# A change to a kernel

A Trainium2 kernel in raw Bass. Each change is traced through the code before it is run; then its result is given, and at the end why.

## The inputs

From the reference program:

~~~python
D_MODEL = 1024
BATCH = 1
SEQ = 512
DEPTH = 2
HEAD_DIM = 64
MLA_HEADS = 6
MLA_NOPE = 64
MLA_ROPE = 32
MLA_V = 64
MLA_Q_LORA = 256
MLA_KV_LORA = 128
NSA_HEADS = 6
NSA_KV_HEADS = 2
NSA_GROUP = NSA_HEADS // NSA_KV_HEADS
NSA_BRANCHES = 3
CMP_LEN = 32
CMP_STRIDE = 16
CMP_HIDDEN = 128
SEL_LEN = 64
SEL_TOPK = 16
WINDOW = 512
SB_HEADS = 4
D_MIX = MLA_HEADS * MLA_V + NSA_HEADS * HEAD_DIM + SB_HEADS * HEAD_DIM
D_FF = 2816
ROPE_THETA = 500000.0
PARTIAL_ROT = HEAD_DIM // 4
Q_BLOCK = 128
EPS = 1e-6
NEG_INF = -1e30
FORCE_SCORE = 1e4
NSA_KV_W = NSA_KV_HEADS * HEAD_DIM
IN_WIDTHS = (MLA_Q_LORA, MLA_KV_LORA, MLA_ROPE,
             NSA_HEADS * HEAD_DIM,
             NSA_KV_W, NSA_KV_W, NSA_KV_W, NSA_KV_W, NSA_KV_W, NSA_KV_W,
             NSA_HEADS * NSA_BRANCHES,
             SB_HEADS * HEAD_DIM, SB_HEADS * HEAD_DIM, SB_HEADS * HEAD_DIM)
D_IN = sum(IN_WIDTHS)
DEPTH_2 = 1
CHUNK = 128
GM_GROUPS = 8
GM_GROUP_DIM = 64
WINDOW_2 = 128
Q_HEADS = 8
def setup_inputs(seed=0):
    out = dict(first_inputs(seed))
    for name, value in second_inputs(seed + 1).items():
        if name != "x":
            out[name + "_2"] = value
    return out
def setup_inputs(seed=0):
    import zlib
    import numpy as np
    out = dict(_drawn_inputs(seed))
    spreads = {}
    factors = {'mla_q_norm': 5.514,
     'mla_kv_norm': 4.479,
     'nsa_gate_bias': 4.326,
     'nsa_cmp_pos_k': 8.0,
     'ffn2_norm': 2.926,
     'attn_norm_g_2': 3.288,
     'gm_v_norm_g_2': 6.896,
     'gm_b_spatial_2': 6.128,
     'attn_sinks_2': 61.112,
     'ffn_norm_g_2': 2.679,
     'router_group_b_2': 3.308,
     'router_expert_b_2': 32.913}
    for name, (base, spread) in spreads.items():
        noise = np.random.default_rng([zlib.crc32(name.encode()), seed]).standard_normal(out[name].shape)
        drawn = base * np.exp(spread * noise) if base else spread * noise
        out[name] = __import__('jax').numpy.asarray(drawn.astype(out[name].dtype))
    for name, factor in factors.items():
        out[name] = (out[name] * factor).astype(out[name].dtype)
    return out
~~~

## The kernel

This version passes the check below. Parts that the changes do not touch are left out, as marked.

~~~python
from contextlib import ExitStack
import numpy as np
import concourse.bass as bass
from concourse import mybir
ALU = mybir.AluOpType
ACT = mybir.ActivationFunctionType
AX = mybir.AxisListType
F32 = mybir.dt.float32
F32R = mybir.dt.float32r
P = 128
S = 512
D = 1024
# ... lines 13 to 32 left out
def constant_table():
# ... lines 34 to 83 left out
    put("tok_ids", np.stack([tok, tok + S * np.arange(2)[None, :, None]], axis=3).reshape(P, -1) + 1)
# ... lines 85 to 146 left out
NX = 16
# ... lines 148 to 157 left out
def build(nc, a, out):
    with ExitStack() as ctx:
        def sb(name, shape):
            return ctx.enter_context(nc.sbuf_tensor(name, shape, F32))
        def sem(name):
            return ctx.enter_context(nc.semaphore(name))
# ... lines 164 to 188 left out
        probs_T = sb("probs_T", [P, 2, S])
# ... lines 190 to 213 left out
        ids_f = sb("ids_f", [P, 2 * NX])
# ... lines 215 to 221 left out
        slot_ids = ctx.enter_context(nc.sbuf_tensor("slot_ids", [P, NX, 2], mybir.dt.int32))
# ... lines 223 to 262 left out
        ws_n = probs_T[:, :, :].rearrange("p a (b c) -> p (a b) c", c=P)
# ... lines 264 to 271 left out
        y_slot = [probs_T, et]
# ... lines 273 to 277 left out
        sums = probs_T[:, 0, :]
# ... lines 279 to 283 left out
        route_sq = [probs[:, c, :] for c in range(3)] + [probs_T[:, c, :] for c in range(2)]
# ... lines 285 to 346 left out
        acc_full = sem("acc_full")
        acc_free = [sem(f"acc_free{i}") for i in range(2)]
        x_final = sem("x_final")
        squared = sem("squared")
# ... lines 351 to 372 left out
        o_hi_ready = sem("o_hi_ready")
        o_split = sem("o_split")
        out_hi_ready = sem("out_hi_ready")
        out_split = sem("out_split")
        gate_held = sem("gate_held")
        gelu_pre = sem("gelu_pre")
        gelu_exp = sem("gelu_exp")
        hidc_full = sem("hidc_full")
        hidc_ready = sem("hidc_ready")
        s_full = sem("s_full")
        max_ready = sem("max_ready")
        exp_ready = sem("exp_ready")
        p_ready = sem("p_ready")
        t_full = sem("t_full")
        pt_ready = sem("pt_ready")
        pv_done = sem("pv_done")
        z_full = sem("z_full")
        log_ready = sem("log_ready")
        sp_ready = sem("sp_ready")
        suffix_full = sem("suffix_full")
        a_exp = sem("a_exp")
        a_ready = sem("a_ready")
        eps_ready = sem("eps_ready")
        rel_full = sem("rel_full")
        xt_full = sem("xt_full")
        turned = sem("turned")
        g2_pre = sem("g2_pre")
        g2_exp = sem("g2_exp")
        ln_pre = sem("ln_pre")
        ln_rstd = sem("ln_rstd")
        vn_ready = sem("vn_ready")
        ws_loaded = sem("ws_loaded")
        gv_loaded = sem("gv_loaded")
        ws_ready = sem("ws_ready")
        relrow_ready = sem("relrow_ready")
        rel_stored = sem("rel_stored")
        bias_loaded = sem("bias_loaded")
        merged_ready = sem("merged_ready")
        sec_hi_ready = sem("sec_hi_ready")
        sec_split = sem("sec_split")
        swa_free = [sem(f"swa_free{i}") for i in range(2)]
        ab_ready = sem("ab_ready")
        ab_hi_ready = sem("ab_hi_ready")
        ab_split = sem("ab_split")
        merged_hi_ready = sem("merged_hi_ready")
        merged_split = sem("merged_split")
        route_pre = sem("route_pre")
        route_exp = sem("route_exp")
        logit_ready = sem("logit_ready")
        counts_full = sem("counts_full")
        member_ready = sem("member_ready")
        passes_ready = sem("passes_ready")
        htok_full = sem("htok_full")
        htok_ready = sem("htok_ready")
# ... lines 427 to 432 stand in the diff
        xe_hi_ready = sem("xe_hi_ready")
        xe_lo_ready = sem("xe_lo_ready")
        ids_held = sem("ids_held")
        slot_loaded = [sem(f"slot_loaded{q}") for q in range(2)]
        x_loaded_w = {t: [sem(f"x{t}_loaded{j}") for j in range(2)] for t in "gud"}
        x_hi_ready = {t: sem(f"x{t}_hi_ready") for t in "gud"}
        x_lo_ready = {t: sem(f"x{t}_lo_ready") for t in "gud"}
        x_used = {t: sem(f"x{t}_used") for t in "gud"}
        slot_turned = sem("slot_turned")
        mine_hi_ready = sem("mine_hi_ready")
        mine_ready = sem("mine_ready")
        xsig_ready = sem("xsig_ready")
        xhid_ready = sem("xhid_ready")
        xhid_turned = sem("xhid_turned")
        xhid_hi_ready = sem("xhid_hi_ready")
        xhid_split = sem("xhid_split")
        yslot_ready = sem("yslot_ready")
        yslot_stored = [sem(f"yslot_stored{q}") for q in range(2)]
        all_stored = sem("all_stored")
        x_turned = sem("x_turned")
        xtok_ready = sem("xtok_ready")
        y_got_b = [sem(f"y_got{b}") for b in range(TB)]
        gfin_loaded = sem("gfin_loaded")
        fin_pre = sem("fin_pre")
        fin_rstd = sem("fin_rstd")
        y_ready = sem("y_ready")
        y_stored = sem("y_stored")
        def at(l, per_layer, n):
            return l * per_layer + n
        B1, BM, B2 = 0, T_FF, T_FF + T_MIX
        F1, FM, F2 = 0, T_FF, T_FF + T_MIX - NHD
        TG = 4 * NSL
        def full_at(l, base, n):
            return at(l, TLF, base + n + 1)
        def mix_full(l, n):
            return full_at(l, FM, n if n <= T_LIN else n - NHD)
        def free_at(l, base, n):
            return at(l, TL // 2, base // 2 + n // 2 + 1)
        def gu_at(l, base, n):
            return at(l, TG, base + n + 1)
        def slices_at(l, ph, n):
            return at(l, 2 * NSL, ph * NSL + n + 1)
        def dmajor(name, p=P):
            return a[name].rearrange("l (c p) f -> l p c f", p=p)
        w_gate = [dmajor("ffn1_w_gate"), dmajor("ffn2_w_gate")]
        w_up = [dmajor("ffn1_w_up"), dmajor("ffn2_w_up")]
        w_down = [dmajor("ffn1_w_down"), dmajor("ffn2_w_down")]
        w_in, w_out = dmajor("w_in"), dmajor("w_out")
        w_uq, w_ukv = dmajor("mla_w_uq"), dmajor("mla_w_ukv")
        x_tok = a["x"].rearrange("a (b p) d -> p (a b) d", p=P)
        y_tok = out.rearrange("a (b p) d -> p (a b) d", p=P)
        x_in = o_T[:, :, :].rearrange("p a b -> p (a b)").rearrange("p (b d) -> p b d", d=D)
        w_in2, w_out2 = dmajor("w_in_2")[0], dmajor("w_out_2")[0]
        w_pa, w_pb = dmajor("w_proj_a_2")[0], dmajor("w_proj_b_2")[0]
# ... lines 487 to 492 left out
        SECOND = ([("u", 0), ("u", 256), ("q", 0), ("v", 0), ("v", 256), ("q", 256), ("kv", 0)]
                  + [("gate", c) for c in range(0, 2048, 256)]
                  + [("pa", 0), ("pa", 512), ("pb", 0), ("pb", 512)]
                  + [("wo", c) for c in range(0, 1024, 256)])
        SEC_DMAS = [4 if n == "q" else 1 for n, _ in SECOND]
        NSEC = len(SECOND)
        SEC_T = ([("wst", b, None) for b in range(2)]
# ... lines 500 to 505 left out
                 + [("pa", c, 15 + c // 4) for c in range(8)]
                 + [("pb", c, 17 + c // 4) for c in range(8)]
                 + [("wo", c, 19 + c // 2) for c in range(8)]
# ... lines 509 to 511 left out
        T2 = {(n, i): j for j, (n, i, _) in enumerate(SEC_T)}
# ... lines 513 to 516 left out
        def _(sp):
# ... lines 518 to 554 left out
            def ffn(l, ph):
                def load(s, sl, ap):
                    if not isinstance(sl, int) or sl > 0 or ph == 0:
                        sp.wait_ge(w_split[s], slices_at(l, ph, sl))
                    else:
                        sp.wait_ge(acc_full, mix_full(l, W_DONE[s]))
                    sp.dma_start(s3(s, KC, FS) if s < 2 else s3(2, 2, D), ap).then_inc(w_loaded[s], 16)
                def up(sl, par):
                    load(0, sl, w_gate[ph][l][:, :, bass.ds(sl * FS, FS)])
                    load(1, sl, w_up[ph][l][:, :, bass.ds(sl * FS, FS)])
                    if l == 0 and ph == 0 and isinstance(sl, int) and sl == 0:
                        params()
                def down(sl, par, last):
                    load(2, sl, w_down[ph][l][:, bass.ds(sl * 2, 2), :])
                run_slices(sp, NSL, up, down)
            def mix_loads(l):
# ... lines 571 to 573 left out
                for n in range(NLM):
# ... lines 575 to 577 left out
                    else:
                        if n - 3 < N_SPLIT:
                            sp.wait_ge(mix_w_split, at(l, N_SPLIT, n - 2))
                        else:
                            sp.wait_ge(acc_full, mix_full(l, LAST_TICKET[n - 3] + 1))
# ... lines 583 to 636 left out
            for n, (name, c0) in enumerate(SECOND):
# ... lines 638 to 643 left out
                else:
                    sp.wait_ge(acc_full, full_at(L, 0, LAST2[n - 3] + 1))
# ... lines 646 to 651 left out
                elif name in ("pa", "pb"):
                    sp.dma_start(s3(s, 4, 512), (w_pa if name == "pa" else w_pb)[:, :, c0:c0 + 512]
                                 ).then_inc(w_loaded[s], 16)
                elif name == "wo":
# ... lines 656 to 660 left out
            sp.wait_ge(acc_full, full_at(L, 0, T2["wo", KC - 1] + 1))
# ... lines 662 to 705 left out
        L = DEPTH
# ... lines 707 to 765 left out
        def _(pe):
# ... lines 767 to 783 left out
            def slices(l, ph):
# ... lines 785 to 815 left out
                def down(sl, par, last):
# ... lines 817 to 820 left out
                    for c in range(KC):
# ... lines 822 to 828 left out
                        m.then_inc(acc_full, 1)
# ... lines 830 to 862 left out
            def attend(l, per, u0, n_units, info, s_done, fr, fbase, head0):
# ... lines 864 to 878 left out
                def values(n):
# ... lines 880 to 885 left out
                    for j, v in enumerate(u["v"]):
                        m = mm(acc[t % 2][u["out"], u["blk"]], v[0:w, :], probs_T[0:w, n % 2, j * P:(j + 1) * P],
# ... lines 888 to 900 left out
            def mix(l):
# ... lines 902 to 915 left out
                for n, (name, i, ld, who) in enumerate(MIX):
# ... lines 917 to 991 left out
                    m.then_inc(acc_full, 1)
# ... lines 993 to 1018 left out
                def sb_values(h):
# ... lines 1020 to 1025 left out
                    m.then_inc(acc_full, 1)
                def out_first(c):
# ... lines 1028 to 1039 left out
                    m.then_inc(acc_full, 1)
                def out_second(c):
                    ld = Q_LOAD
                    ps = acc_wait(l, BM, OUT_T["q", c])
                    linear(ps, ld % 3, D, c * P, P, o_T[:, 6:8, :], 2).then_inc(acc_full, 1)
# ... lines 1045 to 1072 left out
            pe.sem_inc(acc_full, 1)
# ... lines 1074 to 1125 left out
            def linear2(n, name, i, ld, kcs=range(KC), ready=None):
# ... lines 1127 to 1130 left out
                if kcs[-1] == KC - 1:
                    m.then_inc(acc_full, 1)
            def spatial(i):
                n = T2["sv", i]
# ... lines 1135 to 1144 left out
                m.then_inc(acc_full, 1)
            def sliding_and_gates():
# ... lines 1147 to 1161 left out
                def values(n):
# ... lines 1163 to 1167 left out
                    for j, v in enumerate(u["v"]):
                        m = mm(score[2 + t % 2][u["out"], u["blk"]], v, probs_T[:, n % 2, j * P:(j + 1) * P],
                               start=j == 0, stop=j == len(u["v"]) - 1, skip_group_check=True)
                    m.then_inc(pv_done, 1)
                taken(pe, L, 0, T2["vtok", 0])
                taken(pe, L, 0, T2["k", 0])
                def half_gate(m):
                    g = m // 2
                    linear2(T2["gate", g], "gate", g, 7 + g // 2, range(4 * (m % 2), 4 * (m % 2) + 4))
# ... lines 1177 to 1192 left out
            for n, (name, i, ld) in enumerate(SEC_T):
# ... lines 1194 to 1233 left out
                elif name in ("pa", "pb"):
                    c0 = 0 if name == "pa" else 4
# ... lines 1236 to 1239 left out
                elif name == "wo":
# ... lines 1241 to 1263 left out
                m.then_inc(acc_full, 1)
# ... lines 1265 to 1350 left out
        def _(act):
# ... lines 1352 to 1357 left out
            def split_mix(l, n):
                dmas = NSL + sum(MIX_DMAS[n % 3:n + 1:3])
                act.wait_ge(w_loaded[n % 3], at(l, 16 * SLOT_DMAS[n % 3], 16 * dmas))
                if n >= 2:
                    act.wait_ge(acc_full, mix_full(l, LAST_TICKET[n - 2] + 1))
                w = LOAD_COLS[n]
                fn(mix_w[n % 2][0][:, 0:w], slot[n % 3][:, 0:w], ACT.Copy).then_inc(mix_w_hi_ready, 1)
            def split_second(n):
                s = n % 3
                act.wait_ge(w_loaded[s], 16 * (L * SLOT_DMAS[s] + sum(SEC_DMAS[s:n + 1:3])))
                if n >= 3:
                    act.wait_ge(acc_full, full_at(L, 0, LAST2[n - 2] + 1))
# ... lines 1370 to 1395 left out
            def enter(k, sq, hi, first_gate=None):
                for c in range(KC):
# ... lines 1398 to 1400 left out
                    fn(hi[:, c, :], x_T[:, c, :], ACT.Copy, scale=gains[:, bass.ds(k, 1), c:c + 1][:, 0, :]
# ... lines 1402 to 1408 left out
            def slices(l, ph):
                gub, fb = ph * 2 * NSL, (F1, F2)[ph]
                def step(sl):
# ... lines 1412 to 1416 left out
                    if later:
                        if not isinstance(sl, int) or sl >= 2:
                            act.wait_ge(acc_full, full_at(l, fb, (sl - 1) * KC))
# ... lines 1420 to 1432 left out
            def attend(l, per, u0, n_units, info, fr, fbase, head0, dest, sink):
# ... lines 1434 to 1446 left out
                def evac_turn(n):
# ... lines 1448 to 1452 left out
                    fn(probs_T[0:r, n % 2, 0:w], turn[n % 2][0:r, 0:w], ACT.Copy).then_inc(pt_ready, 1)
# ... lines 1454 to 1472 left out
            def mix(l):
                split_mix(l, 1)
                row_scale(l * 3 + 1)
                for n, (name, i, ld, who) in enumerate(MIX):
                    if who == "act":
                        act.wait_ge(acc_full, mix_full(l, n + 1))
# ... lines 1479 to 1515 left out
                def split_out(j):
                    ld = P_LOAD[j]
                    act.wait_ge(w_loaded[ld % 3], at(l, 16 * SLOT_DMAS[ld % 3], 16 * (NSL + sum(MIX_DMAS[ld % 3:ld + 1:3]))))
                    if j >= 2:
                        act.wait_ge(acc_full, mix_full(l, OUT_T["p", 2 * j - 3] + 1))
# ... lines 1521 to 1533 left out
                def shares(h):
                    act.wait_ge(suffix_full, at(l, SB_HEADS, h + 1))
                    if h >= 2:
                        act.wait_ge(acc_full, mix_full(l, OUT_T["sb", h - 2] + 1))
# ... lines 1538 to 1540 left out
                def sb_out(h):
                    t = OUT_T["sb", h]
                    act.wait_ge(acc_full, mix_full(l, t + 1))
# ... lines 1544 to 1585 left out
            def sliding_and_gates():
# ... lines 1587 to 1595 left out
                def evac_turn(n):
# ... lines 1597 to 1600 left out
                    fn(probs_T[:, n % 2, 0:w], turn[n % 2][:, 0:w], ACT.Copy).then_inc(pt_ready, 1)
# ... lines 1602 to 1608 left out
                def gate_out(g):
                    n = T2["gate", g]
                    act.wait_ge(acc_full, full_at(L, 0, n + 1))
                    if g == 8:
                        taken(act, L, 0, T2["sv", 2])
                        taken(act, L, 0, T2["sv", 3])
                    fn((sig_a if g < 8 else sig_b)[:, g % 8, :], acc[n % 2][:, :], ACT.Tanh, scale=0.5
                       ).then_inc(acc_free[n % 2], 1)
                    if g % 2 == 1:
                        split_second(7 + g // 2 + 2)
                exps(0)
                exps(1)
                for n in range(NSW):
                    if n + 2 < NSW:
                        exps(n + 2)
                    evac_turn(n)
                    if n % 2 == 1:
                        gate_out(n // 2)
                    if n == SV_STEP:
                        for c in range(4):
                            act.wait_ge(ab_ready, 4)
                            fn(ab_hi[c], ab_T[:, c, :], ACT.Copy).then_inc(ab_hi_ready, 1)
                    if n >= 1:
                        head_out(n - 1)
                head_out(NSW - 1)
                act.drain()
                for c in range(4, 8):
                    fn(ab_hi[c], ab_T[:, c, :], ACT.Copy).then_inc(ab_hi_ready, 1)
            TANH_AT = {("q", 0): (0,), ("q", 1): (1,), ("v", 0): (2,), ("v", 1): (3,), ("v", 2): (4, 5), ("v", 3): (6, 7)}
            for n, (name, i, ld) in enumerate(SEC_T):
                if (name, i) == ("gate", 0):
                    sliding_and_gates()
                if name in ("v", "q", "k", "vtok"):
                    act.wait_ge(acc_full, full_at(L, 0, n + 1))
                    ps = acc[n % 2][:, :]
                    if name == "v":
                        b, hf = i % 2, i // 2
                        m = fn(vtok[:, 2 * b:2 * b + 2, hf * 256:(hf + 1) * 256],
                               ps.rearrange("p (a b) -> p a b", b=256), ACT.Copy, scale=0.5)
                    elif name == "q":
                        m = fn(q2[:, i, :], ps, ACT.Copy, scale=HD ** -0.5)
                    elif name == "k":
                        m = fn(k2, ps, ACT.Copy)
                    elif name == "vtok":
                        m = fn(v2.rearrange("p a b -> p (a b)"), ps, ACT.Copy)
                    m.then_inc(acc_free[n % 2], 1)
                if ld is not None and name != "gate" and LAST2[ld] == n and 3 < ld + 2 < NSEC:
                    split_second(ld + 2)
                for j in TANH_AT.get((name, i), ()):
                    gelu_tanh(j)
                if name == "k":
                    act.wait_ge(ssq_full, 3 * L + 2)
                    fn(rstd[:, :], turn[0][:, :], ACT.Ln, scale=1.0 / D, bias=eps[:, :])
                    act.wait_ge(ln_pre, 1)
                    fn(lnst[:, 2, :], lnst[:, 1, :], ACT.Ln, scale=1.0 / 512, bias=eps[:, :])
                    act.drain()
                    fn(rstd[:, :], rstd[:, :], ACT.Exp, scale=-0.5).then_inc(rstd_ready, 1)
                    fn(lnst[:, 3, :], lnst[:, 2, :], ACT.Exp, scale=-0.5).then_inc(ln_rstd, 1)
                if name == "pb":
                    act.wait_ge(merged_ready, i + 1)
                    fn(merged_hi[:, i, :], sig_a[:, i, :], ACT.Copy).then_inc(merged_hi_ready, 1)
                if name == "route":
                    k = 3 * L + 2
                    for c in range(KC):
                        act.wait_ge(x_final, k * KC + c + 1)
                        fn(route_sq[c], x_T[:, c, :], ACT.Square).then_inc(squared, 1)
                        fn(h_T[:, c, :], x_T[:, c, :], ACT.Copy, scale=gains[:, k, c:c + 1]).then_inc(h_ready, 1)
                    row_scale(k)
                    act.wait_ge(rstd_turned, L + 1)
                    fn(rstd_T[:, :], turn[1][:, :].rearrange("p (b t) -> p b t", t=P)[:, :, 0], ACT.Copy
                       ).then_inc(rstd_T_ready, 1)
                    act.drain()
                    for j in range(2 * TB):
                        act.wait_ge(htok_full, j + 1)
                        fn(h_tok[:, j // 2, (j % 2) * S:(j % 2 + 1) * S], turn[j % 2][:, :], ACT.Copy,
                           scale=rstd_T[:, j // 2:j // 2 + 1]).then_inc(htok_ready, 1)
                        if j % 2 == 1:
                            act.wait_ge(htok_ready, j + 1)
                            act.dma_start(h_dram[(j // 2) * P:(j // 2 + 1) * P, :], h_tok[:, j // 2, :]
                                          ).then_inc(h_stored, 16)
            def split_x(t, n):
                for j in range(2):
                    act.wait_ge(x_loaded_w[t][j], n * 16 + 16)
                    fn(x_hi[t][j][:, :], x_raw[t][j], ACT.Copy).then_inc(x_hi_ready[t], 1)
            def mine_out(n, q):
                act.wait_ge(slot_turned, n + 1)
                for t in range(2):
                    fn(mine_hi[q][:, 4 * t:4 * t + 4, :], turn[t][:, :].rearrange("p (c t) -> p c t", t=P), ACT.Copy
                       ).then_inc(mine_hi_ready, 1)
            def hidden_out(n):
                act.wait_ge(xhid_turned, n + 1)
                fn(xhid_hi[:, :, :], turn[0][:, :].rearrange("p (c t) -> p c t", t=P), ACT.Copy).then_inc(xhid_hi_ready, 1)
            def slots_out(n, q, fresh=False):
                act.wait_ge(x_used["d"], n * 2 + 4)
                if not fresh:
                    act.wait_ge(yslot_stored[q], n * 8 - 8 * q)
                for t in range(2):
                    m = fn(y_slot[q][:, t, :], acc[t][:, :], ACT.Copy)
                m.then_inc(yslot_ready, 1)
            def step(n, q, first=False, last=None, fresh=False):
                if not first:
                    split_x("d", n - 1)
                act.wait_ge(x_used["g"], n * 2 + 4)
                if not first:
                    act.wait_ge(xhid_ready, n)
                fn(sig, score[q][:, :], ACT.Tanh, scale=0.5).then_inc(xsig_ready, 1)
                if not first:
                    hidden_out(n - 1)
                if last is None:
                    split_x("g", n + 1)
                    mine_out(n + 1, 1 - q)
                    split_x("u", n + 1)
                else:
                    for j in range(2):
                        act.wait_ge(xe_loaded[j], last * 16 + 16)
                        fn(x_hi["g"][j][:, :], x_raw["g"][j], ACT.Copy).then_inc(xe_hi_ready, 1)
                if not first:
                    slots_out(n - 1, 1 - q, fresh)
            split_x("g", 0)
            split_x("u", 0)
# ... lines 1729 to 1766 left out
        def _(dve):
# ... lines 1768 to 1782 left out
            def low(l, nth, c):
                hi, lo = mix_h if nth == 1 else (h_hi, h_lo)
                dve.wait_ge(h_hi_ready, at(l, 3 * KC, nth * KC + c + 1))
                V.scalar_tensor_tensor(lo[:, c, :], x_T[:, c, :], gains[:, bass.ds(l * 3 + nth, 1), c:c + 1][:, 0, :],
# ... lines 1787 to 1813 left out
            def slices(l, ph):
# ... lines 1815 to 1842 left out
                def down(sl, last=False, chunks=range(KC)):
                    for c in chunks:
                        dve.wait_ge(acc_full, full_at(l, base, sl * KC + c + 1))
# ... lines 1846 to 1947 left out
            def mix(l):
# ... lines 1949 to 1966 left out
                for n, (name, i, ld, who) in enumerate(MIX):
                    ps = acc[n % 2]
                    if who == "dve":
                        dve.drain()
                        dve.wait_ge(acc_full, mix_full(l, n + 1))
# ... lines 1972 to 1978 left out
                    if name == "gate":
                        V.tensor_tensor(gates[:, :, :], ps[:, 0:72].rearrange("p (b g) -> p b g", g=18),
                                        gbias[:, bass.ds(l, 1), :].broadcast_to([P, TB, 18]), ALU.add
# ... lines 1982 to 1990 left out
                        for c in range(3):
                            m = V.scalar_tensor_tensor(lora[:, c, :], lora[:, c, :],
                                                       lgains[:, bass.ds(l, 1), c:c + 1][:, 0, :],
# ... lines 1994 to 2040 left out
                def add_out(part, c):
                    t = OUT_T[part, c]
                    dve.wait_ge(acc_full, mix_full(l, t + 1))
# ... lines 2044 to 2071 left out
                    dve.drain().then_inc(x_final, 1)
                    if c >= 1:
                        low(l, 2, c - 1)
                    if c in (4, 5):
                        split_weights(l, 1, 0, 0, half=c - 4)
                low(l, 2, KC - 1)
                add_squares(l * 3 + 2, ffn_sq, KC - 1)
            def first_max(x, top, hit, desc, n, best, out_):
                V.tensor_reduce(rx[:, 12, :, top:top + 1], x, AX.X, ALU.max)
                dve.drain()
                V.tensor_tensor(hit, x, rx[:, 12, :, top:top + 1].broadcast_to([P, TB, n]), ALU.is_equal)
                dve.drain()
                V.tensor_tensor(hit, hit, cst(desc).unsqueeze(1).broadcast_to([P, TB, n]), ALU.mult)
                dve.drain()
                V.tensor_reduce(rx[:, 12, :, best:best + 1], hit, AX.X, ALU.max)
                dve.drain()
                V.tensor_tensor(out_, hit, rx[:, 12, :, best:best + 1].broadcast_to([P, TB, n]), ALU.is_equal)
                dve.drain()
            def route(n, ps):
                V.tensor_tensor(lg[:, :, :], ps[:, 0:80].rearrange("p (b g) -> p b g", g=20),
                                rb[:, :].unsqueeze(1).broadcast_to([P, TB, 20]), ALU.add
                                ).then_inc(acc_free[n % 2], 1)
                dve.drain()
                gl = lg[:, :, 0:4]
                first_max(gl, 0, rx[:, 2, :, 0:4], "desc4", 4, 1, rx[:, 3, :, 0:4])
                V.tensor_tensor(rx[:, 0, :, 0:4], gl, rx[:, 12, :, 0:1].broadcast_to([P, TB, 4]), ALU.subtract
                                ).then_inc(route_pre, 1)
                V.tensor_scalar(rx[:, 4, :, 0:4], rx[:, 3, :, 0:4], -NEG, NEG, ALU.mult, ALU.add)
                dve.drain()
                V.tensor_tensor(rx[:, 5, :, :].rearrange("p b (g e) -> p b g e", e=4),
                                lg[:, :, 4:20].rearrange("p b (g e) -> p b g e", e=4),
                                rx[:, 4, :, 0:4].unsqueeze(3).broadcast_to([P, TB, 4, 4]), ALU.add)
                dve.drain()
                first_max(rx[:, 5, :, :], 2, rx[:, 6, :, :], "desc16", 16, 3, rx[:, 7, :, :])
                V.tensor_scalar(rx[:, 8, :, :], rx[:, 7, :, :], NEG, None, ALU.mult)
                dve.drain()
                V.tensor_tensor(rx[:, 8, :, :], rx[:, 8, :, :], rx[:, 5, :, :], ALU.add)
                dve.drain()
                first_max(rx[:, 8, :, :], 4, rx[:, 6, :, :], "desc16", 16, 5, rx[:, 9, :, :])
                V.tensor_tensor(member[:, :, :], rx[:, 7, :, :], rx[:, 9, :, :], ALU.add).then_inc(member_ready, 1)
                V.tensor_tensor(rx[:, 10, :, 0:1], rx[:, 12, :, 4:5], rx[:, 12, :, 2:3], ALU.subtract
                                ).then_inc(route_pre, 1)
                tok = cst("tok_ids").rearrange("p (k b t) -> p k b t", k=2, t=2)
                for k in range(2):
                    V.tensor_tensor(id_vals[:, TB * k:TB * k + TB, :].rearrange("p b (e t) -> p b e t", t=2),
                                    rx[:, 7 + 2 * k, :, :].unsqueeze(3).broadcast_to([P, TB, NX, 2]),
                                    tok[:, k].unsqueeze(2).broadcast_to([P, TB, NX, 2]), ALU.mult)
            def route_weights():
                dve.wait_ge(route_exp, 1)
                V.tensor_reduce(rx[:, 12, :, 6:7], rx[:, 1, :, 0:4], AX.X, ALU.add)
                dve.wait_ge(route_exp, 2)
                V.tensor_scalar(rx[:, 12, :, 7:8], rx[:, 11, :, 0:1], 1.0, None, ALU.add)
                dve.drain()
                V.tensor_tensor(rx[:, 12, :, 7:8], rx[:, 12, :, 7:8], rx[:, 12, :, 6:7], ALU.mult)
                dve.drain()
# ... lines 2127 to 2132 stand in the diff
            V.memset(eps[:, :], EPS).then_inc(eps_ready, 1)
            for c in range(KC):
                dve.wait_ge(xt_full, c + 1)
                V.tensor_copy(x_T[:, c, :], turn[c % 2][:, :]).then_inc(x_final, 1)
                dve.drain()
            for l in range(DEPTH):
                if l == 0:
                    for c in range(KC):
                        low(l, 0, c)
                        if c == 0:
                            split_weights(l, 0, 0, 0)
                else:
                    low(l, 0, KC - 1)
                add_squares(l * 3, ffn_sq, KC - 1)
                slices(l, 0)
                mix(l)
                slices(l, 1)
            def turned_weights(i):
                n = T2["wst", i]
                dve.wait_ge(acc_full, full_at(L, 0, n + 1))
                V.tensor_tensor(ws_T[:, 4 * i:4 * i + 4, :], acc[n % 2][:, :].rearrange("p (g t) -> p g t", t=P),
                                cst("tril").unsqueeze(1).broadcast_to([P, 4, P]), ALU.mult
                                ).then_inc(acc_free[n % 2], 1)
            def evac_u(i):
                n = T2["u", i]
                dve.wait_ge(acc_full, full_at(L, 0, n + 1))
                V.scalar_tensor_tensor(u_T[:, i, :], acc[n % 2][:, :], 0.5, rt[:, :], ALU.mult, ALU.mult
                                       ).then_inc(acc_free[n % 2], 1)
            def norm_both():
                def scaled(chunks):
                    for c in chunks:
                        V.scalar_tensor_tensor(h_T[:, c, :], x_T[:, c, :], g_both[:, 1, c:c + 1],
                                               rt[:, :], ALU.mult, ALU.mult).then_inc(h_ready, 1)
                        if c >= 1:
                            low(c - 1)
                def low(c):
                    dve.drain()
                    dve.wait_ge(h_hi_ready, 3 * KC * L + KC + c + 1)
                    V.tensor_tensor(mix_h[1][:, c, :], h_T[:, c, :], mix_h[0][:, c, :], ALU.subtract).then_inc(h_split, 1)
                def add(cs):
                    out = gated2[0]
                    for c in cs:
                        dve.drain()
                        m = V.tensor_tensor(out, h_T[:, 0, :] if c == 1 else out, h_T[:, c, :], ALU.add)
                    return m
                low_both(KC - 1)
                for i in range(2):
                    turned_weights(i)
                for c in range(1, KC - 1):
                    dve.wait_ge(squared, (3 * L + 1) * KC + c + 1)
                    m = V.tensor_tensor(o_T[:, 0, :], o_T[:, 0, :], o_T[:, c, :], ALU.add)
                    dve.drain()
                m.then_inc(summed, 1)
                split_second(1)
# ... lines 2187 to 2247 left out
            def sliding_and_gates():
# ... lines 2249 to 2275 left out
                for n in range(NSW):
# ... lines 2277 to 2284 left out
                    if n == SV_STEP:
                        for i in range(4):
                            t = T2["sv", i]
                            dve.wait_ge(acc_full, full_at(L, 0, t + 1))
# ... lines 2289 to 2299 left out
            def gelu_at(j):
                taken(dve, L, 0, T2["u", j] if j < 4 else T2["v", 2 + (j - 4) // 2])
# ... lines 2302 to 2306 left out
            for n, (name, i, ld) in enumerate(SEC_T):
                ps = acc[n % 2]
                if (name, i) == ("gate", 0):
                    sliding_and_gates()
                    taken(dve, L, 0, T2["gate", 14])
                    taken(dve, L, 0, T2["gate", 15])
                if name in ("pa", "pb", "wo", "routet"):
                    dve.wait_ge(acc_full, full_at(L, 0, n + 1))
                if name == "pa":
# ... lines 2316 to 2320 left out
                                           ).then_inc(acc_free[n % 2], 1)
                    dve.drain()
                    V.tensor_tensor(sig_a[:, i, :], sig_a[:, i, :], gv, ALU.add).then_inc(merged_ready, 1)
                    if i >= 1:
                        merged_low(i - 1)
                for part, j in GELU2.get((name, i), ()):
                    part(j)
                if (name, i) == ("q", 2):
                    center()
                if ld is not None and name != "gate" and LAST2[ld] == n and 3 < ld + 2 < NSEC:
                    split_second(ld + 2)
                if (name, i) == ("pb", 7):
                    merged_low(7)
                if name == "wo":
                    V.scalar_tensor_tensor(x_T[:, i, :], ps[:, :], 0.5, x_T[:, i, :], ALU.mult, ALU.add
                                           ).then_inc(acc_free[n % 2], 1)
                    dve.drain().then_inc(x_final, 1)
                    if i >= 2:
                        dve.wait_ge(squared, (3 * L + 2) * KC + i)
                        m = V.tensor_tensor(route_sq[0], route_sq[0], route_sq[i - 1], ALU.add)
                        if i == KC - 1:
                            m.then_inc(summed, 1)
                elif name == "route":
                    dve.wait_ge(rstd_ready, 3 * L + 3)
                    dve.wait_ge(acc_full, full_at(L, 0, n + 1))
                    V.tensor_tensor(logit_T, ps[0:20, :], rstd[0:20, :], ALU.mult).then_inc(acc_free[n % 2], 1)
                    dve.drain().then_inc(logit_ready, 1)
                elif name == "routet":
                    route(n, ps)
                elif name == "rank":
                    dve.wait_ge(counts_full, 1)
                    V.tensor_reduce(row_of[:, 0, :], score[3][:, 64:128].rearrange("p (b e) -> p e b", e=16), AX.X, ALU.add)
                    dve.drain()
                    V.tensor_reduce(passes[:, 0:1], row_of[:, 0, :], AX.X, ALU.max)
                    dve.drain()
                    V.tensor_scalar(passes[:, 1:2], passes[:, 0:1], float(P), 1.0, ALU.is_gt, ALU.add)
                    for j in range(2, TB):
                        dve.drain()
                        V.scalar_tensor_tensor(passes[:, 1:2], passes[:, 0:1], float(j * P), passes[:, 1:2],
                                               ALU.is_gt, ALU.add)
                    dve.drain()
                    V.tensor_copy(n_passes[:, :], passes[:, 1:2]).then_inc(passes_ready, 1)
                    dve.wait_ge(acc_full, full_at(L, 0, n + 1))
                    for k in range(2):
                        m = V.tensor_tensor(rx[:, 2 + k, :, :], ps[:, 0:64].rearrange("p (b e) -> p b e", e=16),
                                            rx[:, 7 + 2 * k, :, :], ALU.mult)
                    m.then_inc(acc_free[n % 2], 1)
                    dve.drain()
                    for k in range(2):
                        V.tensor_reduce(rank[:, k, :], rx[:, 2 + k, :, :], AX.X, ALU.add)
                    dve.drain()
            def slot_onehots(ps_):
                for j in range(2 * TB):
                    V.tensor_scalar(onehot[:, j, :], cst("iota"), rank[:, j // TB, j % TB:j % TB + 1], None,
                                    ALU.is_equal).then_inc(onehot_ready, 1)
# ... lines 2376 to 2381 stand in the diff
                dve.drain()
                V.tensor_copy(slot_ids.rearrange("p e t -> p (e t)"), ids_f[:, :]).then_inc(ids_ready, 1)
                V.tensor_scalar(rank[:, :, :], rank[:, :, :], -float(P), None, ALU.add)
            def split_x(t, n, chunks=(0, 1)):
                for j in chunks:
                    dve.wait_ge(x_hi_ready[t], n * 2 + j + 1)
                    V.tensor_tensor(x_lo[t][j][:, :], x_raw[t][j], x_hi[t][j][:, :], ALU.subtract
                                    ).then_inc(x_lo_ready[t], 1)
            def mine_split(n, q):
                for t in range(2):
                    dve.wait_ge(mine_hi_ready, n * 2 + t + 1)
                    m = V.tensor_tensor(mine_lo[q][:, 4 * t:4 * t + 4, :], turn[t][:, :].rearrange("p (c t) -> p c t", t=P),
                                        mine_hi[q][:, 4 * t:4 * t + 4, :], ALU.subtract)
                m.then_inc(mine_ready, 1)
            def hidden_split(n):
                dve.wait_ge(xhid_hi_ready, n + 1)
                V.tensor_tensor(xhid_lo[:, :, :], turn[0][:, :].rearrange("p (c t) -> p c t", t=P), xhid_hi[:, :, :],
                                ALU.subtract).then_inc(xhid_split, 1)
            def step(n, q, first=False, last=None):
                if not first:
                    split_x("d", n - 1)
                    hidden_split(n - 1)
                if last is None:
                    split_x("g", n + 1, (0,))
                    mine_split(n + 1, 1 - q)
                    split_x("g", n + 1, (1,))
                dve.wait_ge(xsig_ready, n + 1)
                V.scalar_tensor_tensor(xhid, sig, 1.0, score[q][:, :], ALU.add, ALU.mult)
                dve.drain()
                dve.wait_ge(x_used["u"], n * 2 + 4)
                V.scalar_tensor_tensor(xhid, xhid, 0.5, score[2 + q][:, :], ALU.mult, ALU.mult).then_inc(xhid_ready, 1)
                if last is None:
                    split_x("u", n + 1)
                else:
                    for j in range(2):
                        dve.wait_ge(xe_hi_ready, last * 2 + j + 1)
                        V.tensor_tensor(x_lo["g"][j][:, :], x_raw["g"][j], x_hi["g"][j][:, :], ALU.subtract
                                        ).then_inc(xe_lo_ready, 1)
            slot_onehots(0)
            split_x("g", 0, (0,))
            slot_numbers(0)
            split_x("g", 0, (1,))
            split_x("u", 0)
            route_weights()
            dve.drain()
            n_p = dve.value_load(n_passes[0:1, 0:1], min_val=1, max_val=TB)
            def x_pass(n0, ps_):
                mine_split(n0, 0)
                step(n0, 0, first=True)
                with dve.Fori(0, NX // 2 - 1) as i:
                    n1 = dve.snap(n0 + i * 2)
                    step(n1 + 1, 1)
                    step(n1 + 2, 0)
                step(n0 + (NX - 1), 1, last=ps_)
                hidden_split(n0 + (NX - 1))
            x_pass(0, 0)
            with dve.If(n_p > 1):
                with dve.Fori(1, n_p) as ps_:
                    n0 = dve.snap(ps_ * NX)
                    slot_onehots(ps_)
                    slot_numbers(ps_)
                    split_x("g", n0)
                    split_x("u", n0)
                    x_pass(n0, ps_)
            def add_experts(b):
                dve.wait_ge(y_got_b[b], 16)
                dve.wait_ge(xtok_ready, 2 * b + 2)
                y = y_got[:, 2 * b, :]
                V.scalar_tensor_tensor(y, y, rx[:, 12, b, 8:9], x_rows[:, b, :], ALU.mult, ALU.add)
                dve.drain()
                V.scalar_tensor_tensor(y, y_got[:, 2 * b + 1, :], rx[:, 12, b, 9:10], y, ALU.mult, ALU.add
                                       ).then_inc(fin_pre, 1)
            def scale_out(b):
                if b % 2 == 0:
                    dve.wait_ge(fin_rstd, b // 2 + 1)
                    V.reciprocal(fin[:, 2, b:b + 2], fin[:, 1, b:b + 2])
                    dve.drain()
                y = y_got[:, 2 * b, :]
                V.scalar_tensor_tensor(y, y, fin[:, 2, b:b + 1], g_fin, ALU.mult, ALU.mult).then_inc(y_ready, 1)
            dve.wait_ge(gfin_loaded, 16)
            for b in range(TB):
                add_experts(b)
            for b in range(TB):
                scale_out(b)
        @block.gpsimd
        def _(pool):
            pool.sem_inc(ids_free, 1)
            pool.wait_ge(relrow_ready, 1)
            pool.wait_ge(acc_full, mix_full(0, T_LIN))
            pool.dma_start(rel_dram, rrow.unsqueeze(1).broadcast_to([8, P, 384])).then_inc(rel_stored, 16)
            pool.wait_ge(rel_stored, 16)
# ... lines 2473 to 2478 stand in the diff
            def gather_slots(e):
                pool.indirect_dma_start(
                    out=slot_in[e % 2], out_offset=None, in_=h_dram,
                    in_offset=bass.IndirectOffsetOnAxis(ap=slot_ids[:, e, 0:1], axis=0),
                    bounds_check=S - 1, oob_is_err=False).then_inc(slot_loaded[e % 2], 16)
            def store_slots(e):
                pool.indirect_dma_start(
                    out=ys_dram, out_offset=bass.IndirectOffsetOnAxis(ap=slot_ids[:, e, 1:2], axis=0),
                    in_=y_slot[e % 2][:, :, :].rearrange("p a b -> p (a b)"), in_offset=None,
                    bounds_check=2 * S - 1, oob_is_err=False).then_inc(yslot_stored[e % 2], 16)
            with pool.Fori(0, n_p) as ps_:
                n0 = pool.snap(ps_ * NX)
                pool.wait_ge(ids_ready, ps_ + 1)
                pool.sem_inc(ids_held, 1)
                gather_slots(0)
                gather_slots(1)
                pool.wait_ge(slot_turned, n0 + 1)
                pool.sem_inc(ids_held, 1)
                gather_slots(2)
                for e in range(NX):
                    if e + 3 < NX:
                        pool.wait_ge(slot_turned, n0 + (e + 2))
                        pool.sem_inc(ids_held, 1)
                        gather_slots(e + 3)
                    pool.wait_ge(yslot_ready, n0 + (e + 2))
                    pool.sem_inc(ids_held, 1)
                    store_slots(e)
                for q in range(2):
                    pool.wait_ge(yslot_stored[q], ps_ * (16 * NX // 2) + 16 * NX // 2)
                    pool.sem_inc(ids_held, 1)
                pool.sem_inc(ids_free, 1)
def kernel(**inputs):
    import concourse.bacc as bacc
    from concourse.bass_utils import run_bass_kernel_spmd as run
    nc = bacc.Bacc("TRN2", target_bir_lowering=False, num_devices=1)
    arrays, args = {}, {}
    tensors = {**inputs, "const": constant_table()}
    for name, value in tensors.items():
        v = np.ascontiguousarray(value)
        arrays[f"in_{name}"] = v
        args[name] = nc.dram_tensor(f"in_{name}", v.shape, mybir.dt.from_np(v.dtype), kind="ExternalInput").ap()
    out = nc.dram_tensor("out", (1, S, D), F32, kind="ExternalOutput").ap()
    build(nc, args, out)
    r = run(nc, [arrays], core_ids=[0])
    return r.results[0]["out"]
~~~

## The check

Each version is built for the chip and then run in the instruction-level simulator with its race detector on. The run must end, and the outputs must be finite and agree with the reference within bounds. A version can fail by a data race, a semaphore race, a deadlock, NaN or inf, wrong values, a read of memory that it has not written, or a refusal by the build. The simulator fills memory that was never written with NaN and refuses most reads of bytes that still belong to an earlier tile. The race detector takes semaphore waits and drains, with what follows from them, as order. Queue order serves between TensorE's matmuls and transposes, except in the row-tile case below; on another engine it does not order a compute instruction's write after an earlier compute instruction's read, whatever the distance. It also counts as data races, when nothing orders them, two engines on one PSUM bank and 32-partition quadrant, reads included; two matmuls from different row tiles of one tiling mode into one bank and quadrant; and two Pool instructions in which different Q7 cores both read or both write the same 16 partitions, the cores being counted from each operand's start partition. A wait on an engine's compute instruction covers its earlier compute instructions. Most reads of SBUF or PSUM bytes last written under another tensor's name are refused, padding included.

## Change 1, to the kernel above

~~~diff
--- before.py
+++ after.py
@@ -427,6 +427,8 @@
         h_stored = sem("h_stored")
         onehot_ready = sem("onehot_ready")
         ids_summed = sem("ids_summed")
+        blank_ready = sem("blank_ready")
+        blank_done = sem("blank_done")
         ids_ready = sem("ids_ready")
         ids_free = sem("ids_free")
         xe_loaded = [sem(f"xe_loaded{j}") for j in range(2)]
@@ -2127,6 +2129,9 @@
                 V.reciprocal(rx[:, 12, :, 8:9], rx[:, 12, :, 7:8])
                 dve.drain()
                 V.tensor_tensor(rx[:, 12, :, 9:10], rx[:, 12, :, 8:9], rx[:, 11, :, 0:1], ALU.mult)
+            V.memset(ids_f[:, :], 4.0 * S)
+            dve.drain()
+            V.tensor_copy(slot_ids.rearrange("p e t -> p (e t)"), ids_f[:, :]).then_inc(blank_ready, 1)
             V.memset(eps_sq[:, :], EPS * EPS)
             V.memset(kcmp_T[:, :, :], 0.0)
             V.memset(arena[:, cmp_in[1] + 2 * S:18000], 0.0)
@@ -2376,6 +2381,7 @@
             def slot_numbers(ps_):
                 dve.wait_ge(ids_summed, ps_ + 1)
                 dve.wait_ge(ids_free, ps_ + 1)
+                dve.wait_ge(blank_done, 16)
                 V.tensor_scalar(ids_f[:, :], score[3][:, 0:2 * NX], 0.0, 4.0 * S, ALU.is_equal, ALU.mult)
                 dve.drain()
                 V.scalar_tensor_tensor(ids_f[:, :], score[3][:, 0:2 * NX], -1.0, ids_f[:, :], ALU.add, ALU.add)
@@ -2473,6 +2479,12 @@
             pool.wait_ge(acc_full, full_at(L, 0, T2["u", 1] + 1))
             pool.dma_start(bias_t, bass.AP(rel_dram.tensor, 127, [[383, P], [384 * P, 8], [1, 256]])
                            ).then_inc(bias_loaded, 16)
+            pool.wait_ge(blank_ready, 1)
+            pool.wait_ge(acc_full, full_at(L, 0, T2["wo", 1] + 1))
+            pool.indirect_dma_start(
+                out=probs_T[:, :, :].rearrange("p a b -> p (a b)"), out_offset=None, in_=a["x"].rearrange("a s d -> (a s) d"),
+                in_offset=bass.IndirectOffsetOnAxis(ap=slot_ids[:, 0, 0:1], axis=0),
+                bounds_check=S - 1, oob_is_err=False).then_inc(blank_done, 16)
             pool.wait_ge(passes_ready, 1)
             n_p = pool.value_load(n_passes[0:1, 0:1], min_val=1, max_val=TB)
             pool.wait_ge(h_stored, 16 * TB)
~~~

### Trace

1. The hunks in order.
- Hunk 1 adds semaphores `blank_ready` and `blank_done`.
- Hunk 2 (DVE, at the start): memset `ids_f` [128, 32] to 2048.0, drain, copy into int32 `slot_ids` [128, 16, 2], increment `blank_ready`.
- Hunk 3 (DVE, `slot_numbers`): adds `dve.wait_ge(blank_done, 16)`.
- Hunk 4 (Pool): waits on `blank_ready` and the second `wo` ticket, then an indirect gather from `x` into `probs_T`, indexed by `slot_ids[:, 0, 0:1]`, with `bounds_check=S - 1`, incrementing `blank_done` by 16.

2. Are the new index bytes valid? `ids_f` and `slot_ids` have their own allocations. The memset is followed by `dve.drain()` before the copy reads it. 4.0 * 512 = 2048 is exact in fp32 and int32. The copy itself carries `blank_ready`, so Pool's `wait_ge(blank_ready, 1)` means the indices have landed. Index column 0 holds 2048 on all 128 partitions.

3. Can the early copy collide with later uses of the two buffers? The next writer of `ids_f` is `slot_numbers`, many DVE drains later. The next writer of `slot_ids` is its `tensor_copy`, behind `dve.wait_ge(blank_done, 16)`. The gather's index read has finished at the full 16, which the Trainium skill on DMA names as the point where all data has landed.

4. Shapes and engine. `probs_T` [128, 2, 512] flattens to 1024 floats per partition; `x` flattened has 512 rows of 1024 floats. There is one index per partition. Pool issues the indirect DMA, the engine the Trainium skill gives for indirect transfers. SBUF to DRAM is the path and PSUM is not touched. Semaphores grow by two; the total cannot be formed from the printed lines.

5. Waits and progress. `blank_ready` needs only early DVE work. The `wo` 1 ticket needs PE, which needs nothing from this Pool point: `rel_stored` and `bias_loaded` are already issued above it. After the gather Pool waits `passes_ready`, which DVE gives in `rank`, before `slot_numbers`. DVE then finds `blank_done` at 16. In later passes the wait is met at once, since nothing clears or further raises it. `blank_done` has one incrementing DMA, so no other increment can meet it. No cycle appears.

6. Who used `probs_T` before? The sliding attention writes it on ACT in `evac_turn`, and PE reads it in `values`. PE issues `wo` 1 after those matmuls, and a wait on that ticket covers earlier PE instructions. The ACT writes preceded the reads through `pt_ready`. The aliases `ws_n` and `sums` have their uses in left-out lines, so their last accesses are not shown.

7. Who uses it next? `route_sq` includes `probs_T[:, c, :]` for c = 0, 1 as its entries 3 and 4. ACT's `route` branch writes `fn(route_sq[c], x_T[:, c, :], ACT.Square)` after `x_final` for c = 3, hence after `wo` 3. ACT does not wait on `blank_done`; DVE waits on it only later. Does the gather write while ACT squares? As far as waits go, nothing orders a write of the gather against those squares or DVE's reads of them.

8. What does the gather write? Every index is 2048; the bound is 511; `oob_is_err=False` skips such a row. All 128 rows are skipped: partition 0, 64 and 127 alike read 2048. So no byte of `probs_T` is moved, and the squares of chunks 3 and 4 keep their values whichever comes first. The completion still has to raise `blank_done`.

9. Is a skipped row an access to the checker? The code gives a hint: `store_slots(e)` and `store_slots(e + 1)` both name all of `ys_dram` and use different semaphores. For e = 0 and 1 the waits on `slot_turned` and `yslot_ready` separate them, and neither waits for store 0 to land. Under whole-operand accounting the two scatters would conflict in the passing version. That fits accounting by rows resolved from indices, under which this gather has none. It bears on the indexed side; whether the direct side is treated likewise is not shown.

10. `y_slot[0]` is also `probs_T`. ACT writes it in `slots_out` only after gathers behind `ids_ready`, which follow `blank_done`. That use is ordered whichever way skipped rows count.

11. Weighing: values, progress, index bytes and shapes hold. The riskiest access is the gather's destination beside `route_sq[3]` and `route_sq[4]`; it is closed by `V.memset(ids_f[:, :], 4.0 * S)` with `bounds_check=S - 1`, which leaves no row to write. If the whole destination were counted, a data race would come first. The forecast is a narrow pass.

Verdict before the run: it passes the check (chance of passing: 51 in 100).

### Result

The version failed with a data race.

~~~text
RaceCondition: Single-core race (core 0)
WRITE(probs_T) without proper synchronization with prior op WRITE(probs_T) that updates blank_done to 16, but this WRITE only waited on blank_done >= 0. The prior op is SDMA packets on SWDGE queue 0 (qPoolDynamic) engines 0,1,2,3,4,5,6,7,8,9,10,11,12,13,14,15 (#2 on engine 0).
Prior Instruction I-17187 :  PL DMACopy out=[dt.float32@probs_T_set:[[1024, 128], [1, 1024]]] in=[dt.float32@in_x_set:[[1024, 512], [1, 1024]], dt.int32@slot_ids_set:[[32, 128], [1, 1]], R[Pool_val_511_17185]] queue=qPoolDynamic mode=Copy oob_is_err=False cce_op=AluOpType.bypass single_packet=False ant_dge_precooked=False  update:S[blank_done]+=16
Current Instruction I-11785 : ACT Activation wait:S[x_final]>=68 out=[dt.float32@probs_T_set:[[1024, 128], [1, 512]]] in=[dt.float32@x_T_set+1536:[[4096, 128], [1, 512]], 0, 1, 0] func=ActivationFunctionType.Square  update:S[squared]++1
~~~

## Trying a fix

Step 7 found this fault: ACT's write is the `route` Square at c = 3, where `x_final` 68 = 8 * 8 + 4, and the `blank_done` gather is the unordered prior write. The whole destination counts. ACT needs `blank_done` at 16 before `route_sq[3]`, which also covers `route_sq[4]`.

~~~diff
--- before.py
+++ after.py
@@ -1674,4 +1674,6 @@
                     for c in range(KC):
                         act.wait_ge(x_final, k * KC + c + 1)
+                        if c == 3:
+                            act.wait_ge(blank_done, 16)
                         fn(route_sq[c], x_T[:, c, :], ACT.Square).then_inc(squared, 1)
                         fn(h_T[:, c, :], x_T[:, c, :], ACT.Copy, scale=gains[:, k, c:c + 1]).then_inc(h_ready, 1)
~~~

ACT now waits for the full gather before either square in `probs_T`; DVE's reads follow through `squared`, and later `y_slot[0]` writes follow in ACT's queue. The gather needs only `blank_ready` and `wo` 1, neither of which needs square 3, so no cycle appears. No count changes. The remaining risk is a use of `probs_T` in left-out lines after `wo` 1, or a later fault hidden by this one. Chance of passing: 88 in 100.

The patched version passed the check.

The run confirms that the added wait orders the squares after the gather, and shows no further fault; the patched version was not run on a chip. The patch cures the missing order. It gives up the overlap of ACT's squares from chunk 3 on, and of the `h_T` copies behind them, with the gather. The wait could also stand before the loop, holding chunks 0 to 2 as well.

## Why change 1 failed

The detector counted the gather's direct destination as written in full although every index was out of bounds; that comes from the message. Before the change no gather stood ahead of the squares, so they needed no wait on one. The Trainium skill, in "DMA: Bandwidth & Descriptors", names the full 16 as the point where all data has landed.

Harm on a chip is unclear (not run): if out-of-bounds rows are skipped, no byte moves; if anything is written, the squares can be spoiled.

The trace in hindsight. Step 7 found the exact pair and the missing wait. Step 8's "So no byte of `probs_T` is moved" is a point about values, which the runs do not refute; it could not answer step 7, because the check asks whether two accesses are ordered.

Step 9 put weight on the wrong side. It took the two scatters into `ys_dram`, where the indices select the written rows, as a hint, and admitted that the direct side "is not shown". Here the indices select rows of `x`; the destination `out=probs_T[:, :, :].rearrange(...)` names every element outright and has `out_offset=None`. That difference was visible before the run and should have left step 7's race standing.

Step 11's claim that the memset and the bound close the access is false for this checker. Step 4's "SBUF to DRAM is the path" has the direction reversed: the gather reads `x` in DRAM and writes `probs_T` in SBUF. Steps 5 and 7, on progress and on the missing order, hold, and step 10's order agrees with the patched version's pass.

To carry over. When an added indirect gather names a reused buffer as its direct destination, check that every later read or write of that buffer is ordered after the gather's full completion, and that the gather is ordered after the earlier uses. Indices that are all out of bounds do not replace that order under this detector.
